# Residual trunk of feed-forward, state-space and gated depthwise-convolution sub-layers

A Trainium2 kernel in Tile, and a series of changes to it. Each change is traced through the code, then its result is given.

The kernel runs six residual sub-layers over an activation `x` that stays in SBUF. Each weight unit is loaded through rawp and split into a high and a low page; `mm3` issues three matmuls per product into PSUM. In `conv`, eight channel blocks are gated and convolved by taps on DVE, by taps on ACT and POOL, by both of these together, or by banded matmuls whose result goes through `c_d` to `cs[i]`. The generators in `queue` and the callbacks in `fin` interleave this work with the input matmuls, and `nk`, a shift taken from block 0, is added to every block before the sums for the normalisation. The framework derives all waits from the order in which the code accesses tiles, and tiles share the slots of their tag: 39 for pages, 5 for tmpp, 2 per tag in statp and 8 in PSUM.

## The inputs

The reference program's inputs, by name, type and shape:

~~~text
x: float32 [1, 512, 1024]
norm_pre: float32 [2, 3, 1024]
norm_post: float32 [2, 3, 1024]
ffn_w1: float32 [2, 2, 1024, 2816]
ffn_w3: float32 [2, 2, 1024, 2816]
ffn_w2: float32 [2, 2, 2816, 1024]
rel_bias: float32 [32, 48]
s5_w_in: float32 [1, 1024, 1024]
s5_a_re: float32 [1, 64, 64]
s5_a_im: float32 [1, 64, 64]
s5_log_dt: float32 [1, 64]
s5_b_re: float32 [1, 64, 64, 16]
s5_b_im: float32 [1, 64, 64, 16]
s5_c_re: float32 [1, 64, 16, 64]
s5_c_im: float32 [1, 64, 16, 64]
s5_d: float32 [1, 1024]
s5_w_glu: float32 [1, 1024, 1024]
s5_b_glu: float32 [1, 1024]
s5_w_out: float32 [1, 1024, 1024]
cv_w_in: float32 [1, 1024, 2048]
cv_b_in: float32 [1, 2048]
cv_dw: float32 [1, 31, 1024]
cv_dw_b: float32 [1, 1024]
cv_ln_g: float32 [1, 1024]
cv_ln_b: float32 [1, 1024]
cv_w_out: float32 [1, 1024, 1024]
cv_b_out: float32 [1, 1024]
gm_w_in: float32 [0, 1024, 4096]
gm_b_in: float32 [0, 4096]
gm_ln_g: float32 [0, 2048]
gm_ln_b: float32 [0, 2048]
gm_w_s: float32 [0, 8, 128, 128]
gm_b_s: float32 [0, 8, 128]
gm_w_out: float32 [0, 2048, 1024]
gm_b_out: float32 [0, 1024]
at_w_qkv: float32 [0, 1024, 9216]
at_w_out: float32 [0, 1024, 1024]
~~~

## The kernel

This version passes the check below. Parts that the changes do not touch are left out, as marked.

~~~python
from contextlib import ExitStack
import concourse.bass as bass
import concourse.tile as tile
from concourse import mybir
from concourse._compat import with_exitstack
F32 = mybir.dt.float32
F32R = mybir.dt.float32r
AF = mybir.ActivationFunctionType
ALU = mybir.AluOpType
P = 128
T = 512
NK = 8
NF = 22
EPS_SUM = 1024e-6
V_PRE, V_POST, V_BGLU, V_CBIN, V_DWB, V_LNG, V_LNB, V_CBOUT, V_DW = 0, 48, 96, 104, 120, 128, 136, 144, 152
CONV_W = 31
ND = 9
C_METHOD = "DGDGTTTX"
X_TAPS = 20
BUD_D = (5, 9, 9, 9, 18, 18)
BUD_G = (7, 7, 7, 7, 12, 12)
@with_exitstack
def trunk(ctx: ExitStack, tc: tile.TileContext, h, plan):
    nc = tc.nc
    PE, ACT, DVE, POOL = nc.tensor, nc.scalar, nc.vector, nc.gpsimd
    ctx.enter_context(tc.manual_schedule())
    cpool = ctx.enter_context(tc.tile_pool(name="cpool", bufs=1))
    pages = ctx.enter_context(tc.tile_pool(name="pages", bufs=39))
    rawp = ctx.enter_context(tc.tile_pool(name="rawp", bufs=3))
    statp = ctx.enter_context(tc.tile_pool(name="statp", bufs=2))
    tmpp = ctx.enter_context(tc.tile_pool(name="tmpp", bufs=5))
    psp = ctx.enter_context(tc.tile_pool(name="psp", bufs=8, space=bass.MemoryType.PSUM))
    count = [0]
    def nm(s):
        count[0] += 1
        return f"{s}{count[0]}"
    def page(dt=F32R):
        return pages.tile([P, 2, T], dt, tag="pg", name=nm("pg"))
    def flat(v):
        return v.rearrange("p a b -> p (a b)")
    def tmp():
        return tmpp.tile([P, T], F32, tag="tmp", name=nm("tmp"))
    def psum():
        return psp.tile([P, T], F32, tag="ps", name=nm("ps"))
    x = cpool.tile([P, NK, T], F32, name="x")
    vec = cpool.tile([P, h["vec"].shape[1]], F32, name="vec")
    gsc = cpool.tile([P, 96], F32, name="gsc")
    ones = cpool.tile([P, P], F32, name="ones")
    eps = cpool.tile([P, 1], F32, name="eps")
    lng = cpool.tile([P, 8], F32, name="lng")
    units = [h[name][i] for name, i in plan["units"]]
    NU = len(units)
# ... lines 53 to 55 left out
    def w_dma(n):
        while ptr["dma"] <= min(n, NU - 1):
            r = rawp.tile([P, 1024], F32, tag="raw", name=nm("raw"))
            nc.sync.dma_start(out=r, in_=units[ptr["dma"]])
            raws[ptr["dma"]] = r
            ptr["dma"] += 1
    def want(n):
        while ptr["split"] <= min(n, NU - 1):
            u = ptr["split"]
            w_dma(u)
            r = raws.pop(u)
            hi, lo = page(), page()
            hv, lv = hi.rearrange("p a b -> p (a b)"), lo.rearrange("p a b -> p (a b)")
            ACT.copy(hv, r)
            lo_engine[0].tensor_tensor(lv, r, hv.bitcast(F32), op=ALU.subtract)
            halves[u] = tuple(v.rearrange("p (k m) -> p k m", m=P) for v in (hv, lv))
            ptr["split"] += 1
            w_dma(u + 3)
    def mm3(out, u, s, xh, xl, start, stop):
        hi, lo = halves[u]
        PE.matmul(out, lhsT=hi[:, s, :], rhs=xh, start=start, stop=False)
        PE.matmul(out, lhsT=hi[:, s, :], rhs=xl, start=False, stop=False)
        PE.matmul(out, lhsT=lo[:, s, :], rhs=xh, start=False, stop=stop)
    def stat(acc):
        ps = psum()
        PE.matmul(ps[:, : acc.shape[1]], lhsT=ones, rhs=acc, start=True, stop=True)
        return ps[:, : acc.shape[1]]
    def rsqrt_steps(ps, y):
        n = y.shape[1]
        y0, u = tmp()[:, :n], tmp()[:, :n]
        ACT.activation(y0, ps, AF.Abs_reciprocal_sqrt, bias=eps)
        return [
            lambda: DVE.scalar_tensor_tensor(u, y0, -0.5, y0, op0=ALU.mult, op1=ALU.mult),
            lambda: DVE.scalar_tensor_tensor(u, ps, EPS_SUM, u, op0=ALU.add, op1=ALU.mult),
            lambda: DVE.scalar_tensor_tensor(y, u, 1.5, y0, op0=ALU.add, op1=ALU.mult),
        ]
    def rsqrt(ps, y):
        for f in rsqrt_steps(ps, y):
            f()
    def stat_tile():
        return statp.tile([P, T], F32, tag="acc", name=nm("acc"))
    def y_tile():
        return statp.tile([P, T], F32, tag="y", name=nm("y"))
    bg = {q: [] for q in "DEKTQP"}
    def pump(q, n=1):
        while n and bg[q]:
            if next(bg[q][0], StopIteration) is StopIteration:
                bg[q].pop(0)
            else:
                n -= 1
    def flush():
        while any(bg.values()):
            for q in "DEQKTP":
                pump(q)
    FULL = slice(0, T)
    HALVES = (slice(0, T // 2), slice(T // 2, T))
    def split_hi(k, cs, xn, pre, acc2):
        ACT.activation(xn[k][:, 0, cs], x[:, k, cs], AF.Copy, scale=gsc[:, pre + k : pre + k + 1])
        if k == 0:
            ACT.activation(acc2[:, cs], x[:, k, cs], AF.Square)
        else:
            sq = tmp()
            ACT.activation(sq[:, cs], x[:, k, cs], AF.Square)
            POOL.tensor_tensor(acc2[:, cs], acc2[:, cs], sq[:, cs], op=ALU.add)
    def split_lo(k, cs, xn, pre):
        g = gsc[:, pre + k : pre + k + 1]
        DVE.scalar_tensor_tensor(
            xn[k][:, 1, cs], x[:, k, cs], g, xn[k][:, 0, cs].bitcast(F32), op0=ALU.mult, op1=ALU.subtract
        )
    def entry_step(k, cs, xn, u0, ps4, outs=range(4)):
        for j in outs:
            mm3(ps4[j][:, cs], u0 + j, k, xn[k][:, 0, cs], xn[k][:, 1, cs], k == 0, k == NK - 1)
    def start(pre):
        xn = [page() for _ in range(NK)]
        acc2 = stat_tile()
        ps4 = [psum() for _ in range(4)]
        want(1)
        for k in range(NK):
# ... lines 134 to 142 left out
    def entry_norm(e):
        ps = stat(e["acc2"])
        e["y"] = y_tile()
        rsqrt(ps, e["y"])
    def proj(u0, nk, rhs, post, nl, pre, xn, bias=None, lead=None):
        acc, acc2 = stat_tile(), stat_tile()
        hp = [page(F32) for _ in range(4)]
        hs = [hp[m // 2][:, m % 2, :] for m in range(NK)]
        un = u0 + nk
        def unit(m, k):
            return u0 + (m * nk + k) // 8, (m * nk + k) % 8
        def product(m, k, ps, cs):
            u, s = unit(m, k)
            mm3(ps, u, s, rhs[k][:, 0, cs], rhs[k][:, 1, cs], k == 0, k == nk - 1)
        def evac(m, ps, cs):
            b = 0.0 if bias is None else bias[:, m : m + 1]
            if m == 0:
                ACT.activation(acc[:, cs], ps, AF.Square, bias=b)
            else:
                sq = tmp()
                ACT.activation(sq[:, cs], ps, AF.Square, bias=b)
                DVE.tensor_tensor(acc[:, cs], acc[:, cs], sq[:, cs], op=ALU.add)
        def copy(m, ps, cs):
            if bias is None:
                DVE.tensor_copy(hs[m][:, cs], ps)
            else:
                DVE.tensor_scalar(hs[m][:, cs], ps, bias[:, m : m + 1], None, op0=ALU.add)
        if lead is not None:
            want(unit(3, nk - 1)[0])
            ps4 = [psum() for _ in range(4)]
            for s in range(2 * nk + 2):
                ck = lead(s)
                if ck:
                    for m in range(4):
                        product(m, ck[1], ps4[m][:, ck[0]], ck[0])
            want(unit(4, nk - 1)[0])
            for m in range(4):
                evac(m, ps4[m], FULL)
                copy(m, ps4[m], FULL)
        pend = None
        for m in range(0 if lead is None else 4, NK - nl):
            ps = psum()
            for k in range(nk):
                if k == 0 or unit(m, k)[1] == 0:
                    want(min(unit(m, k)[0] + 2, un - 1))
                product(m, k, ps, FULL)
                if k == 1 and pend:
                    evac(*pend)
                    copy(*pend)
# ... lines 192 to 197 left out
        want(un - 1)
        if pre is not None:
            want(un + 2)
        ACT.preload_act_table(AF.Abs_reciprocal_sqrt)
        last = range(NK - nl, NK)
        A, B = HALVES
        n = T // 2
        y = y_tile()
        for m in last:
            ps = psum()[:, :n]
            for k in range(nk):
                product(m, k, ps, A)
            evac(m, ps, A)
            copy(m, ps, A)
        psb = {}
        for i, (m, k) in enumerate((m, k) for m in last for k in range(nk)):
            if i == 8:
                sa = stat(acc[:, A])
                if pre is not None:
                    want(un + 3)
                rsqrt(sa, y[:, A])
            if k == 0:
                psb[m] = psum()[:, :n]
            product(m, k, psb[m], B)
            if k == nk - 1 and m != NK - 1:
                evac(m, psb[m], B)
                copy(m, psb[m], B)
        pb = psb[NK - 1]
        todo = [(cs, k) for cs in HALVES for k in range(NK)]
        ps4 = [psum() for _ in range(4)] if pre is not None else None
        ts = {}
        def scaled(cs, k):
            ts[cs.start, k] = t = tmp()
            DVE.tensor_tensor(t[:, cs], hs[k][:, cs], y[:, cs], op=ALU.mult)
        def added(cs, k):
            t = ts.pop((cs.start, k))
            DVE.scalar_tensor_tensor(
                x[:, k, cs], t[:, cs], gsc[:, post + k : post + k + 1], x[:, k, cs], op0=ALU.mult, op1=ALU.add
            )
            if pre is not None:
                split_hi(k, cs, xn, pre, acc2)
            else:
                (nc.sync, nc.scalar)[k % 2].dma_start(out=h["out"][:, k, cs], in_=x[:, k, cs])
# ... lines 241 to 262 left out
        def evac(m, pa, pb):
            y = e["y"]
            a, b = tmp(), tmp()
            DVE.tensor_tensor(a, pa, y, op=ALU.mult)
            ACT.activation(a, a, AF.Silu)
            DVE.tensor_tensor(b, pb, y, op=ALU.mult)
            DVE.tensor_tensor(a, a, b, op=ALU.mult)
            t = page()
            ACT.copy(t[:, 0, :], a)
            DVE.tensor_tensor(t[:, 1, :], a, t[:, 0, :].bitcast(F32), op=ALU.subtract)
            g.append(t)
# ... lines 274 to 300 left out
    if any(k == "s5" for k, _ in plan["subs"]):
        drp = ctx.enter_context(tc.tile_pool(name="drp", bufs=1, space=bass.MemoryType.DRAM))
        tab_d = drp.tile([8, P, 3584], F32, name="tab_d")
        f_d = drp.tile([256, P], F32, name="f_d")
        u_d = drp.tile([8, P, T], F32, name="u_d")
        y_d = drp.tile([8, P, T], F32, name="y_d")
        m4 = cpool.tile([P, 32], F32, name="m4")
    def s5_params(tb, F):
# ... lines 309 to 315 left out
        def new():
            return free.pop()
        def tt(a, b, op, o=None):
            o = new() if o is None else o
            DVE.tensor_tensor(o, a, b, op=op)
            return o
        def ts(a, c, op, c2=None, op2=None, o=None):
            o = new() if o is None else o
            if op2 is None:
                DVE.tensor_scalar(o, a, c, None, op0=op)
            else:
                DVE.tensor_scalar(o, a, c, c2, op0=op, op1=op2)
            return o
        def stt(a, c, b, op, op2, o=None):
            o = new() if o is None else o
            DVE.scalar_tensor_tensor(o, a, c, b, op0=op, op1=op2)
            return o
        M, A, S = ALU.mult, ALU.add, ALU.subtract
        MAGIC = 12582912.0
        def rnd(v):
            ts(v, MAGIC, A, o=v)
            return ts(v, MAGIC, S, o=v)
        def give(*vs):
            free.extend(vs)
# ... lines 340 to 392 left out
        def cmul(a, b, o):
            t1, t2 = tt(a[0], b[0], M), tt(a[1], b[1], M)
            t3, t4 = tt(a[0], b[1], M), tt(a[1], b[0], M)
            tt(t1, t2, S, o=o[0])
            tt(t3, t4, A, o=o[1])
            give(t1, t2, t3, t4)
            return o
# ... lines 400 to 460 left out
    def s5_turn(tb):
        H = page(F32).rearrange("p r (q c) -> p r q c", c=16)
# ... lines 463 to 473 left out
        for i in range(8):
            E = page(F32).rearrange("p r (q c) -> p r q c", q=4)
# ... lines 476 to 488 left out
    def s5_in():
        M, A, S = ALU.mult, ALU.add, ALU.subtract
        def load(i):
            bt, fb = page(F32), page(F32)
            nc.sync.dma_start(out=flat(bt), in_=h["s5b"][i, :, :1024])
            for t in range(4):
                src = f_d[t * 64 + i * 8 : t * 64 + i * 8 + 8, :].rearrange("r c -> (r c)")
                nc.sync.dma_start(out=flat(fb)[32 * t : 32 * t + 32, :], in_=src.partition_broadcast(32))
            return bt, fb
# ... lines 498 to 510 left out
    def s5_ops(tb, F):
        M, A, S = ALU.mult, ALU.add, ALU.subtract
        Fv = F.rearrange("p (t i r q) -> p t i r q", t=4, i=8, r=2)
        quads = lambda z: z.rearrange("p (q k g) -> p q k g", q=4, k=4)
        def load(i):
            cb = page(F32)
            nc.sync.dma_start(out=flat(cb)[:, :640], in_=h["s5b"][i, :, 1024:])
            return flat(cb)[:, :640].rearrange("p (n q g) -> p n q g", n=5, q=4)
        def kernels(i, v, qm, bx, ps):
            for q in range(4):
                for r in range(2):
                    PE.matmul(
                        ps[:, q * P : q * P + P],
                        lhsT=bx[:, r, q * P : q * P + P],
                        rhs=qm[:, r, q].rearrange("p k g -> p (k g)"),
                        start=r == 0,
                        stop=r == 1,
                    )
            bg["T"].append(toeplitz(i, v, bx, ps))
            yield
        def toeplitz(i, v, bx, ps):
            mm = bx[:, 0, :]
            DVE.memset(mm, 0.0)
            mv, pv = quads(mm), quads(ps)
            for t in range(4):
                s = slice(32 * t, 32 * t + 32)
                DVE.tensor_copy(mv[s, :, t:4, :], pv[s, :, 0 : 4 - t, :])
                DVE.tensor_tensor(mv[s, :, t, :], mv[s, :, t, :], v[s, 4], op=A)
            nc.sync.dma_start(out=tab_d[i, :, 3072:3584], in_=mm)
            yield
        nxt = load(0)
        for i in range(8):
# ... lines 543 to 548 left out
            for r, (n0, n1) in enumerate((("ar", "nai"), ("nai", "nar"))):
                for o, ks in ((qm[:, r], slice(0, 4)), (q4[:, r].unsqueeze(2), slice(4, 5))):
                    nk = ks.stop - ks.start
                    t = (w, w2)[r][:, : 128 * nk].rearrange("p (q k g) -> p q k g", q=4, k=nk)
                    c0, c1 = (v[:, j].unsqueeze(2).to_broadcast([P, 4, nk, 32]) for j in (0, 1))
                    w0, w1 = (pows[n][:, :, ks].unsqueeze(3).to_broadcast([P, 4, nk, 32]) for n in (n0, n1))
                    eng = (DVE, POOL)[r]
                    eng.tensor_tensor(o, c0, w0, op=M)
                    eng.tensor_tensor(t, c1, w1, op=M)
                    eng.tensor_tensor(o, o, t, op=A)
            yield
            dst = tab_d[i, :, 1024:2048].rearrange("p (r q k g) -> p r q k g", r=2, q=4, k=4)
            for r in range(2):
                nc.sync.dma_start(
                    out=dst[:, r, :, 0:3].rearrange("p q k g -> p q (k g)"),
                    in_=qm[:, r, :, 1:4].rearrange("p q k g -> p q (k g)"),
                )
                nc.sync.dma_start(out=dst[:, r, :, 3], in_=q4[:, r])
            f0, f1 = (Fv[:, 3, i, r].unsqueeze(2).to_broadcast([P, 4, 32]) for r in range(2))
            t = w[:, :P].rearrange("p (q g) -> p q g", q=4)
# ... lines 569 to 574 left out
            for r in range(2):
                ACT.copy(quads(bx[:, r]), bb[:, r].unsqueeze(2).to_broadcast([P, 4, 4, 32]))
            bg["K"].append(kernels(i, v, qm, bx, psum()))
            yield
    def s5_prep():
        def params():
            p0, p1 = (flat(page(F32)) for _ in range(2))
            F, tb = p0[:, 640:896], {}
            for j, n in enumerate(("ar", "ai", "nar", "nai")):
                tb[n] = p0[:, 160 * j : 160 * j + 160].rearrange("p (q k) -> p q k", k=5)
            for j, n in enumerate(("er", "ei")):
                tb[n] = p1[:, 224 * j : 224 * j + 224].rearrange("p (j q) -> p j q", j=7)
            tb["turn"] = lambda: bg["E"].append(s5_turn(tb))
            yield from s5_params(tb, F)
            bg["Q"].append(s5_ops(tb, F))
            bg["P"].append(s5_in())
        bg["D"].append(params())
    def s5(e, post, pre):
        u0, xn = e["u"], e["xn"]
        M, A, D = ALU.mult, ALU.add, ALU.subtract
        tabs, wk, st, yf, yhl = {}, {}, {}, {}, {}
        yfp = [None] * 4
        quad = lambda v: v.rearrange("p (q c) -> p q c", q=4)
        def load(i, parts):
            if i > 7:
                return
            for a in parts:
                v = page(F32)
                n = 512 if a == 3 else 1024
                nc.sync.dma_start(out=flat(v)[:, :n], in_=tab_d[i, :, 1024 * a : 1024 * a + n])
                tabs.setdefault(i, {})[a] = v.rearrange("p r (q s) -> p r q s", q=4)
        def stack(i):
            if i > 7:
                return
            u, mu = tmp(), tabs[i][3]
            DVE.tensor_tensor(u, banks.pop(i), e["y"], op=M)
            nc.sync.dma_start(out=u_d[i], in_=u)
            src = u_d[i].rearrange("(q f) (t c) -> t f q c", q=4, t=4)
            for t in range(4):
                nc.sync.dma_start(out=mu[32 * t : 32 * t + 32, 1], in_=src[t])
        def inputs(i):
            p, mu = tabs[i][0], tabs[i][3]
            wk[i] = [quad(psum()) for _ in range(2)]
            for r, b in enumerate(wk[i]):
                for j in range(4):
                    PE.matmul(b[:, j, :], lhsT=p[:, r, j, :], rhs=mu[:, 1, j, :], start=True, stop=True)
        def turn(i):
            b0, b1 = wk[i]
            c, s = tabs[i][2][:, 0], tabs[i][2][:, 1]
            X, Y = (page(F32).rearrange("p r (q c) -> p r q c", q=4) for _ in range(2))
# ... lines 625 to 629 left out
            POOL.tensor_tensor(X[:, 1], X[:, 1], Y[:, 1], op=D)
            cf = tmp()
            POOL.memset(quad(cf)[:, :, 0:1], 0.0)
            ACT.copy(quad(cf)[:, :, 1:], m4[:, 4 * i : 4 * i + 4].unsqueeze(2).to_broadcast([P, 4, P - 1]))
            wk[i] = X, Y, cf
        def scan(i):
# ... lines 636 to 642 left out
            S = page(F32).rearrange("p r (q c) -> p r q c", q=4)
# ... lines 644 to 647 left out
        def back(i):
            X, Y, cf = wk.pop(i)
            S = st[i]
            n = P - 1
            c, s = (tabs[i][2][:, r, :, :n] for r in range(2))
            DVE.tensor_tensor(S[:, 1, :, 1:], Y[:, 0, :, :n], s, op=M)
            POOL.tensor_tensor(S[:, 1, :, 1:], S[:, 1, :, 1:], Y[:, 1, :, :n], op=A)
            DVE.tensor_tensor(X[:, 0, :, :n], Y[:, 0, :, :n], c, op=M)
            DVE.tensor_tensor(S[:, 0, :, 1:], X[:, 0, :, :n], X[:, 1, :, :n], op=D)
        def outputs(i):
            p, q, E, mu = (tabs[i][a] for a in range(4))
            del tabs[i]
            S = st.pop(i)
            ps = psum()
            for j in range(4):
                o = ps[:, j * P : j * P + P]
                PE.matmul(o, lhsT=mu[:, 0, j, :], rhs=mu[:, 1, j, :], start=True, stop=False)
                PE.matmul(o, lhsT=q[:, 0, j, :], rhs=S[:, 0, j, :], start=False, stop=False)
                PE.matmul(o, lhsT=q[:, 1, j, :], rhs=S[:, 1, j, :], start=False, stop=True)
            ys = tmp()
            ACT.activation(ys, ps, AF.Gelu_apprx_tanh)
            dst = y_d[i].rearrange("(q f) (t c) -> t f q c", q=4, t=4)
            for t in range(4):
                nc.sync.dma_start(out=dst[t], in_=quad(ys[32 * t : 32 * t + 32, :]))
            if i % 2 == 0:
                yfp[i // 2] = page(F32)
            yf[i] = yfp[i // 2][:, i % 2, :]
            nc.sync.dma_start(out=yf[i], in_=y_d[i])
        def parts(i):
            if i < 0:
                return
            t = page()
            ACT.copy(t[:, 0, :], yf[i])
            DVE.tensor_tensor(t[:, 1, :], yf[i], t[:, 0, :].bitcast(F32), op=D)
            yhl[i] = t
        banks = {j: e["ps"][j] for j in range(4)}
        def win(j, norm=False):
            want(u0 + j + 1)
            banks[j] = psum()
            for k in range(NK):
                mm3(banks[j], u0 + j, k, xn[k][:, 0, :], xn[k][:, 1, :], k == 0, k == NK - 1)
                if norm and k == 4:
                    entry_norm(e)
        g0 = u0 + 8
        g4 = []
        def glu_step(k):
            if k < 0:
                return
            if k == 0:
                g4.extend(psum() for _ in range(4))
            for j in range(4):
                mm3(g4[j], g0 + j, k, yhl[k][:, 0, :], yhl[k][:, 1, :], k == 0, k == NK - 1)
# ... lines 700 to 717 left out
        for i in range(1, 8):
# ... lines 719 to 724 left out
            stack(i + 3)
            back(i - 1)
            scan(i)
            if i == 2:
# ... lines 729 to 731 left out
        parts(5)
        back(7)
        glu_step(5)
        outputs(7)
# ... lines 736 to 741 left out
        def gate(j, ps):
            sg = tmp()
            ACT.activation(sg, ps, AF.Sigmoid, bias=vec[:, V_BGLU + j : V_BGLU + j + 1])
            DVE.tensor_tensor(sg, sg, yf[j], op=M)
            t = page()
            ACT.copy(t[:, 0, :], sg)
            DVE.tensor_tensor(t[:, 1, :], sg, t[:, 0, :].bitcast(F32), op=D)
            z.append(t)
        want(g0 + 4)
        for j in range(4):
            gate(j, g4[j])
        for j in range(4, 8):
            want(g0 + j + 1)
            ps = psum()
            for k in range(NK):
                mm3(ps, g0 + j, k, yhl[k][:, 0, :], yhl[k][:, 1, :], k == 0, k == NK - 1)
            gate(j, ps)
        return proj(u0 + 16, NK, z, post, 2, pre, [page() for _ in range(NK)])
    if any(k == "conv" for k, _ in plan["subs"]):
        drc = ctx.enter_context(tc.tile_pool(name="drc", bufs=1, space=bass.MemoryType.DRAM))
        z_d = drc.tile([8, P, T], F32, name="z_d")
        c_d = drc.tile([8, P, T], F32, name="c_d")
    def conv(e, post, pre):
        u0, xn = e["u"], e["xn"]
        M, A, S = ALU.mult, ALU.add, ALU.subtract
        nat = lambda v: v.rearrange("p (c t) -> p t c", t=4)
        per = lambda v: v.rearrange("p (t c) -> p t c", t=4)
        quad = lambda v: v.rearrange("p (q c) -> p q c", q=4)
        cp = [page(F32) for _ in range(4)]
        cs = [cp[i // 2][:, i % 2, :] for i in range(NK)]
        sums, kp = page(F32), page(F32)
        s1, s2, nk = sums[:, 0, :], sums[:, 1, :], kp[:, 0, :]
        zs, ops = {}, {}
        queue = {"D": [], "G": []}
        fin = []
        def dw(i, w):
            return vec[:, V_DW + 31 * i + w : V_DW + 31 * i + w + 1]
        def gate(i, pa, pb):
            y = e["y"]
            a, b = tmp(), tmp()
            DVE.tensor_tensor(b, pb, y, op=M)
            ACT.activation(b, b, AF.Sigmoid, bias=vec[:, V_CBIN + 8 + i : V_CBIN + 9 + i])
            DVE.tensor_tensor(a, pa, y, op=M)
            bi = vec[:, V_CBIN + i : V_CBIN + i + 1]
            if C_METHOD[i] == "T":
                DVE.scalar_tensor_tensor(a, a, bi, b, op0=A, op1=M)
                nc.sync.dma_start(out=z_d[i], in_=a)
                z = pages.tile([P, 4, P + 8], F32, tag="pg", name=nm("pg"))
                POOL.memset(z[:, :, 0:8], 0.0)
                src = z_d[i].rearrange("(q f) (t c) -> t f q c", q=4, t=4)
                for t in range(4):
                    nc.sync.dma_start(out=z[32 * t : 32 * t + 32, :, 8:], in_=src[t])
                zs[i] = z
                return
            z = flat(page(F32))
            POOL.memset(z[:, 0:32], 0.0)
            DVE.scalar_tensor_tensor(nat(z[:, 32:544]), per(a), bi, per(b), op0=A, op1=M)
            n = {"D": CONV_W, "G": 0, "X": X_TAPS}[C_METHOD[i]]
            fp = flat(page(F32)) if n else None
            f = [fp[:, :T], fp[:, T:]] if n else None
            if n:
                queue["D"].append(taps_dve(i, z, n, f))
            if n < CONV_W:
                queue["G"].append(taps_pool(i, z, n, f))
        def total(i, a, b, eng):
            eng.tensor_tensor(per(cs[i]), nat(a), nat(b), op=A)
            fin.append(lambda: shifted(i))
        def taps_dve(i, z, n, acc):
            last = n < CONV_W
            for w in range(n):
                v = z[:, 2 + w : 2 + w + T]
                a = acc[w % 2]
                if w == 0 and last:
                    DVE.scalar_tensor_tensor(nat(a), nat(v), dw(i, w), per(nk), op0=M, op1=A)
                elif w == 0:
                    DVE.tensor_scalar(a, v, dw(i, w), None, op0=M)
                elif w == 1:
                    DVE.tensor_scalar(a, v, dw(i, w), vec[:, V_DWB + i : V_DWB + i + 1], op0=M, op1=A)
                else:
                    DVE.scalar_tensor_tensor(a, v, dw(i, w), a, op0=M, op1=A)
                yield
            if last:
                DVE.tensor_tensor(acc[0], acc[0], acc[1], op=A)
            else:
                total(i, acc[0], acc[1], DVE)
            yield
        def taps_pool(i, z, n, part):
            gp, hp = flat(page(F32)), flat(page(F32))
            acc, free = gp[:, :T], [gp[:, T:], hp[:, :T], hp[:, T:]]
            for w in range(n, CONV_W):
                v = z[:, 2 + w : 2 + w + T]
                if w == n:
                    b = vec[:, V_DWB + i : V_DWB + i + 1] if n == 0 else 0.0
                    ACT.activation(acc, v, AF.Identity, scale=dw(i, w), bias=b)
                else:
                    a = free[w % 3]
                    ACT.activation(a, v, AF.Copy, scale=dw(i, w))
                    if w < CONV_W - 1 or n:
                        POOL.tensor_tensor(acc, acc, a, op=A)
                    else:
                        total(i, acc, a, POOL)
                yield
            if n:
                fin.append(lambda: total(i, acc, part[0], DVE))
        def shifted(i):
            if i == 0:
                ps = psum()
                PE.matmul(ps, lhsT=ones, rhs=cs[0], start=True, stop=True)
                ACT.activation(nk, ps, AF.Copy, scale=-1.0 / P)
                fin.append(lambda: sums_of(0))
            else:
                sums_of(i)
        seen = []
        def sums_of(i):
            if C_METHOD[i] == "T":
                DVE.scalar_tensor_tensor(cs[i], cs[i], vec[:, V_DWB + i : V_DWB + i + 1], nk, op0=A, op1=A)
            elif C_METHOD[i] != "X":
                DVE.tensor_tensor(cs[i], cs[i], nk, op=A)
            if not seen:
                ACT.activation(s2, cs[i], AF.Square)
            else:
                sq = tmp()
                ACT.activation(sq, cs[i], AF.Square)
                DVE.tensor_tensor(s1, cs[seen[0]] if len(seen) == 1 else s1, cs[i], op=A)
                DVE.tensor_tensor(s2, s2, sq, op=A)
            seen.append(i)
        def operators(i):
            t = C_METHOD[:i].count("T")
            op = []
            for a in range(5):
                v = flat(page(F32))
                n = min(1024, 4 * ND * P - 1024 * a)
                nc.sync.dma_start(out=v[:, :n], in_=h["toep"][t, :, 1024 * a : 1024 * a + n])
                op += [v[:, P * d : P * d + P] for d in range(n // P)]
            ops[i] = op
        def banded(i):
            z, op = zs.pop(i), ops.pop(i)
            ps = psum()
            for q in range(4):
                for d in range(ND):
                    PE.matmul(
                        ps[:, q * P : q * P + P],
                        lhsT=op[ND * q + d],
                        rhs=z[:, q, 8 - d : 8 - d + P],
                        start=d == 0,
                        stop=d == ND - 1,
                    )
            c = tmp()
            ACT.copy(c, ps)
            dst = c_d[i].rearrange("(q f) (t c) -> t f q c", q=4, t=4)
            for t in range(4):
                nc.sync.dma_start(out=dst[t], in_=quad(c[32 * t : 32 * t + 32, :]))
            nc.sync.dma_start(out=cs[i], in_=c_d[i])
            fin.append(lambda: shifted(i))
        def step(kind, n):
            while n and queue[kind]:
                if next(queue[kind][0], StopIteration) is StopIteration:
                    queue[kind].pop(0)
                else:
                    n -= 1
        def finish():
            now, fin[:] = list(fin), []
            for f in now:
                f()
        tt = [i for i in range(NK) if C_METHOD[i] == "T"]
        pend = None
        want(u0 + 7)
        for i in range(2, NK):
            want(u0 + 2 * i + 1)
            pa, pb = psum(), psum()
            for j, ps in enumerate((pa, pb)):
                for k in range(NK):
                    mm3(ps, u0 + 2 * i + j, k, xn[k][:, 0, :], xn[k][:, 1, :], k == 0, k == NK - 1)
                    if i == 2 and j == 0 and k == 4:
                        entry_norm(e)
            want(u0 + 2 * i + 3)
            if i == 2:
                ACT.preload_act_table(AF.Sigmoid)
                for n in range(2):
                    gate(n, e["ps"][2 * n], e["ps"][2 * n + 1])
            else:
                gate(*pend)
            pend = i, pa, pb
            if i in tt:
                operators(i)
            finish()
            step("D", BUD_D[i - 2])
            step("G", BUD_G[i - 2])
            if i - 2 in tt:
                banded(i - 2)
        gate(*pend)
        want(u0 + 16 + 3)
        for i in (6, 7):
            if i in tt:
                banded(i)
        while queue["D"] or queue["G"]:
            step("D", 2)
            step("G", 1)
        while fin:
            finish()
        ACT.preload_act_table(AF.Abs_reciprocal_sqrt)
        p1, p2 = stat(s1), stat(s2)
        q, v, y0, w = tmp(), tmp(), tmp(), tmp()
        yp = page(F32)
        y, my = yp[:, 0, :], yp[:, 1, :]
        for cs_ in HALVES:
            ACT.activation(q[:, cs_], p1[:, cs_], AF.Square, scale=1.0 / 32)
            DVE.tensor_tensor(v[:, cs_], p2[:, cs_], q[:, cs_], op=S)
            ACT.activation(y0[:, cs_], v[:, cs_], AF.Abs_reciprocal_sqrt, bias=eps)
        ACT.preload_act_table(AF.Silu)
        def newton(c):
            return [
                lambda: DVE.scalar_tensor_tensor(w[:, c], y0[:, c], -0.5, y0[:, c], op0=M, op1=M),
                lambda: DVE.scalar_tensor_tensor(w[:, c], v[:, c], EPS_SUM, w[:, c], op0=A, op1=M),
                lambda: DVE.scalar_tensor_tensor(y[:, c], w[:, c], 1.5, y0[:, c], op0=A, op1=M),
                lambda: DVE.scalar_tensor_tensor(my[:, c], p1[:, c], 1.0 / 1024, y[:, c], op0=M, op1=M),
            ]
        for f in newton(HALVES[0]):
            f()
        side = newton(HALVES[1])
        rhs = [page() for _ in range(NK)]
        todo = [(c, k) for c in HALVES for k in range(NK)]
        def lead(s):
            if s < len(todo):
                c, k = todo[s]
                DVE.tensor_tensor(cs[k][:, c], cs[k][:, c], y[:, c], op=M)
                if side:
                    side.pop(0)()
                DVE.tensor_tensor(cs[k][:, c], cs[k][:, c], my[:, c], op=S)
                ACT.activation(
# ... lines 972 to 982 left out
    for k in range(NK):
        nc.sync.dma_start(out=x[:, k, :], in_=h["x"][:, k, :])
        if k == 0:
            w_dma(1)
    w_dma(2)
    DVE.memset(ones, 1.0)
    DVE.memset(eps, EPS_SUM)
    for i, (lay, sub) in enumerate([(a, b) for a in range(2) for b in range(3)]):
# ... lines 991 to 1002 left out
    for i, (kind, idx) in enumerate(subs):
        pre = subs[i + 1][1] * 8 if i + 1 < len(subs) else None
        post = 48 + idx * 8
        if kind == "ffn":
            e = ffn(e, post, pre)
        elif kind == "s5":
            e = s5(e, post, pre)
        else:
            e = conv(e, post, pre)
def lay_out(inputs, subs):
# ... lines 1013 to 1015 left out
    def cols(v):
        return v.reshape(-1, P).T
    def square(w):
        return np.ascontiguousarray(w.reshape(-1, P, w.shape[1] // P, P).transpose(2, 1, 0, 3)).reshape(-1, P, 1024)
    for kind, idx in subs:
        i, s = divmod(idx, 3)
        if kind == "ffn":
# ... lines 1023 to 1027 left out
            units += [(f"w13_{idx}", n) for n in range(44)] + [(f"w2_{idx}", n) for n in range(22)]
        elif kind == "s5":
            for n in ("w_in", "w_glu", "w_out"):
                h["s5_" + n] = square(a["s5_" + n][0])
                units += [("s5_" + n, m) for m in range(8)]
            two = lambda v: v[0].reshape(32, 2, 64).transpose(1, 2, 0).reshape(P, 32)
            dt = np.broadcast_to(a["s5_log_dt"][:, :, None], (1, 64, 64))
            h["s5p"] = np.concatenate([two(a["s5_a_re"]), two(a["s5_a_im"]), two(dt)], 1)
# ... lines 1036 to 1053 left out
                [bt.transpose(2, 1, 0, 3).reshape(8, P, 1024), nat.transpose(2, 1, 0, 3).reshape(8, P, 640)], 2
            )
            h["ident"] = np.eye(P, dtype=np.float32)
        else:
            w = square(a["cv_w_in"][0]).reshape(2, 8, P, 1024)
            h["cv_w_in"] = np.ascontiguousarray(w.transpose(1, 0, 2, 3)).reshape(16, P, 1024)
            h["cv_w_out"] = square(a["cv_w_out"][0])
            units += [("cv_w_in", m) for m in range(16)] + [("cv_w_out", m) for m in range(8)]
            toep = np.zeros((NK, 4, 32, 4, ND, 4, 32), np.float32)
            taps = a["cv_dw"][0].reshape(CONV_W, NK, 4, 32)
            f = np.arange(32)
            for dl in range(ND):
                for t in range(4):
                    for t2 in range(4):
                        w = 30 - (4 * dl + t2 - t)
                        if 0 <= w < CONV_W:
                            toep[:, t, f, :, dl, t2, f] = taps[w].transpose(2, 0, 1)
            toep = toep.reshape(NK, P, 4 * ND * P)
            h["toep"] = toep[[i for i in range(NK) if C_METHOD[i] == "T"]]
    parts = [cols(a["norm_pre"].reshape(-1)), cols(a["norm_post"].reshape(-1))]
    parts += [cols(a[n][0]) for n in ("s5_b_glu", "cv_b_in", "cv_dw_b", "cv_ln_g", "cv_ln_b", "cv_b_out")]
    parts.append(a["cv_dw"][0].reshape(CONV_W, NK, P).transpose(2, 1, 0).reshape(P, NK * CONV_W))
    h["vec"] = np.ascontiguousarray(np.concatenate(parts, 1))
    xt = a["x"][0].reshape(T // 4, 4, NK, P).transpose(3, 2, 1, 0)
    h["x"] = np.ascontiguousarray(xt).reshape(P, NK, T)
    return h, {"units": units, "subs": subs}
SUBS = [("ffn", 0), ("s5", 1), ("ffn", 2), ("ffn", 3), ("conv", 4), ("ffn", 5)]
def kernel(**inputs):
    import numpy as np
    import concourse.bacc as bacc
    from concourse.bass_utils import run_bass_kernel_spmd
    arrays, plan = lay_out(inputs, SUBS)
    nc = bacc.Bacc("TRN2", target_bir_lowering=False, num_devices=1)
    h = {n: nc.dram_tensor(n, v.shape, mybir.dt.from_np(v.dtype), kind="ExternalInput").ap() for n, v in arrays.items()}
    h["out"] = nc.dram_tensor("out", (P, NK, T), F32, kind="ExternalOutput").ap()
    with tile.TileContext(nc) as tc:
        trunk(tc, h, plan)
# ... lines 1091 to 1094 left out
~~~

## The check

Each version is built for the chip and then run in the instruction-level simulator with its race detector on. The run must end, and the outputs must be finite and agree with the reference within bounds. A version can fail by a data race (a PSUM bank conflict among them), a semaphore race, a deadlock, NaN or inf, wrong values, a read of memory that it has not written, or a refusal by the build. The simulator fills memory that was never written with NaN and refuses most reads of bytes that still belong to an earlier tile. Tile gives a tile its slot at its first write; tiles of one tag take their slots in the order in which the code first writes them, while other ready work may be reordered; a deadlock over slots is found when the kernel is built.

## Change 1, to the kernel above

This one passes the check and is taken as given; a later change starts from it.

~~~diff
--- before.py
+++ after.py
@@ -811,7 +811,7 @@
             for w in range(n):
                 v = z[:, 2 + w : 2 + w + T]
                 a = acc[w % 2]
-                if w == 0 and last:
+                if w == 0 and i == NK - 1:
                     DVE.scalar_tensor_tensor(nat(a), nat(v), dw(i, w), per(nk), op0=M, op1=A)
                 elif w == 0:
                     DVE.tensor_scalar(a, v, dw(i, w), None, op0=M)
@@ -820,7 +820,7 @@
                 else:
                     DVE.scalar_tensor_tensor(a, v, dw(i, w), a, op0=M, op1=A)
                 yield
-            if last:
+            if n < CONV_W:
                 DVE.tensor_tensor(acc[0], acc[0], acc[1], op=A)
             else:
                 total(i, acc[0], acc[1], DVE)
~~~

## Change 2, on top of change 1

~~~diff
--- before.py
+++ after.py
@@ -15,10 +15,9 @@
 V_PRE, V_POST, V_BGLU, V_CBIN, V_DWB, V_LNG, V_LNB, V_CBOUT, V_DW = 0, 48, 96, 104, 120, 128, 136, 144, 152
 CONV_W = 31
 ND = 9
-C_METHOD = "DGDGTTTX"
-X_TAPS = 20
-BUD_D = (5, 9, 9, 9, 18, 18)
-BUD_G = (7, 7, 7, 7, 12, 12)
+C_TAPS = (31, 0, 16, None, None, None, None, 20)
+BUD_D = (6, 9, 9, 16, 16, 16)
+BUD_G = (7, 7, 7, 13, 13, 13)
 @with_exitstack
 def trunk(ctx: ExitStack, tc: tile.TileContext, h, plan):
     nc = tc.nc
@@ -769,8 +768,7 @@
         quad = lambda v: v.rearrange("p (q c) -> p q c", q=4)
         cp = [page(F32) for _ in range(4)]
         cs = [cp[i // 2][:, i % 2, :] for i in range(NK)]
-        sums, kp = page(F32), page(F32)
-        s1, s2, nk = sums[:, 0, :], sums[:, 1, :], kp[:, 0, :]
+        nk = stat_tile()
         zs, ops = {}, {}
         queue = {"D": [], "G": []}
         fin = []
@@ -783,7 +781,7 @@
             ACT.activation(b, b, AF.Sigmoid, bias=vec[:, V_CBIN + 8 + i : V_CBIN + 9 + i])
             DVE.tensor_tensor(a, pa, y, op=M)
             bi = vec[:, V_CBIN + i : V_CBIN + i + 1]
-            if C_METHOD[i] == "T":
+            if C_TAPS[i] is None:
                 DVE.scalar_tensor_tensor(a, a, bi, b, op0=A, op1=M)
                 nc.sync.dma_start(out=z_d[i], in_=a)
                 z = pages.tile([P, 4, P + 8], F32, tag="pg", name=nm("pg"))
@@ -796,7 +794,7 @@
             z = flat(page(F32))
             POOL.memset(z[:, 0:32], 0.0)
             DVE.scalar_tensor_tensor(nat(z[:, 32:544]), per(a), bi, per(b), op0=A, op1=M)
-            n = {"D": CONV_W, "G": 0, "X": X_TAPS}[C_METHOD[i]]
+            n = C_TAPS[i]
             fp = flat(page(F32)) if n else None
             f = [fp[:, :T], fp[:, T:]] if n else None
             if n:
@@ -807,7 +805,6 @@
             eng.tensor_tensor(per(cs[i]), nat(a), nat(b), op=A)
             fin.append(lambda: shifted(i))
         def taps_dve(i, z, n, acc):
-            last = n < CONV_W
             for w in range(n):
                 v = z[:, 2 + w : 2 + w + T]
                 a = acc[w % 2]
@@ -848,25 +845,32 @@
                 ps = psum()
                 PE.matmul(ps, lhsT=ones, rhs=cs[0], start=True, stop=True)
                 ACT.activation(nk, ps, AF.Copy, scale=-1.0 / P)
-                fin.append(lambda: sums_of(0))
-            else:
-                sums_of(i)
+                have.append(0)
+            fin.append(lambda: sums_of(i)) if i == 0 or not have else sums_of(i)
+        have = []
         seen = []
         def sums_of(i):
-            if C_METHOD[i] == "T":
+            if not have:
+                fin.append(lambda: sums_of(i))
+                return
+            if C_TAPS[i] is None:
                 DVE.scalar_tensor_tensor(cs[i], cs[i], vec[:, V_DWB + i : V_DWB + i + 1], nk, op0=A, op1=A)
-            elif C_METHOD[i] != "X":
+            elif i < NK - 1:
                 DVE.tensor_tensor(cs[i], cs[i], nk, op=A)
-            if not seen:
-                ACT.activation(s2, cs[i], AF.Square)
-            else:
-                sq = tmp()
-                ACT.activation(sq, cs[i], AF.Square)
-                DVE.tensor_tensor(s1, cs[seen[0]] if len(seen) == 1 else s1, cs[i], op=A)
-                DVE.tensor_tensor(s2, s2, sq, op=A)
-            seen.append(i)
+            sq = tmp()
+            ACT.activation(sq, cs[i], AF.Square)
+            seen.append((cs[i], sq))
+        def add_sums():
+            if not ps12:
+                ps12.extend((psum(), psum()))
+            while seen:
+                first, last = not added, len(added) == NK - 1
+                for ps, v in zip(ps12, seen.pop(0)):
+                    PE.matmul(ps, lhsT=ones, rhs=v, start=first, stop=last)
+                added.append(0)
+        ps12, added = [], []
         def operators(i):
-            t = C_METHOD[:i].count("T")
+            t = C_TAPS[:i].count(None)
             op = []
             for a in range(5):
                 v = flat(page(F32))
@@ -903,9 +907,10 @@
             now, fin[:] = list(fin), []
             for f in now:
                 f()
-        tt = [i for i in range(NK) if C_METHOD[i] == "T"]
+        banks = [i for i in range(NK) if C_TAPS[i] is None]
         pend = None
         want(u0 + 7)
+        operators(banks[0])
         for i in range(2, NK):
             want(u0 + 2 * i + 1)
             pa, pb = psum(), psum()
@@ -922,25 +927,26 @@
             else:
                 gate(*pend)
             pend = i, pa, pb
-            if i in tt:
-                operators(i)
             finish()
             step("D", BUD_D[i - 2])
             step("G", BUD_G[i - 2])
-            if i - 2 in tt:
-                banded(i - 2)
+            if i - 1 in banks:
+                banded(i - 1)
+                if i < NK - 1:
+                    operators(i)
         gate(*pend)
         want(u0 + 16 + 3)
-        for i in (6, 7):
-            if i in tt:
-                banded(i)
         while queue["D"] or queue["G"]:
             step("D", 2)
             step("G", 1)
+            if len(added) < 5:
+                finish()
+                add_sums()
         while fin:
             finish()
+            add_sums()
         ACT.preload_act_table(AF.Abs_reciprocal_sqrt)
-        p1, p2 = stat(s1), stat(s2)
+        p1, p2 = ps12
         q, v, y0, w = tmp(), tmp(), tmp(), tmp()
         yp = page(F32)
         y, my = yp[:, 0, :], yp[:, 1, :]
@@ -1069,7 +1075,7 @@
                         if 0 <= w < CONV_W:
                             toep[:, t, f, :, dl, t2, f] = taps[w].transpose(2, 0, 1)
             toep = toep.reshape(NK, P, 4 * ND * P)
-            h["toep"] = toep[[i for i in range(NK) if C_METHOD[i] == "T"]]
+            h["toep"] = toep[[i for i in range(NK) if C_TAPS[i] is None]]
     parts = [cols(a["norm_pre"].reshape(-1)), cols(a["norm_post"].reshape(-1))]
     parts += [cols(a[n][0]) for n in ("s5_b_glu", "cv_b_in", "cv_dw_b", "cv_ln_g", "cv_ln_b", "cv_b_out")]
     parts.append(a["cv_dw"][0].reshape(CONV_W, NK, P).transpose(2, 1, 0).reshape(P, NK * CONV_W))
~~~

The change replaces C_METHOD by C_TAPS, moves the banded work earlier, and sums cs[i] and its squares by matmuls into ps12. Two things are to be checked: whether the sq tiles held in seen until add_sums leave tmpp slots that later tmp() writes can get without a deadlock, and whether part[0] of block 2 is complete before total reads it.

`finish()` at i = 6 writes nk, then makes sq tiles for blocks 1 and 4; at i = 7 it makes those for 3, 0 and 5. (`if not have` had deferred block 3.) Those five fill tmpp before any `add_sums`. Next come c of `banded(6)` and a, b of `gate(7)`. The Trainium skill's "TensorE: Matmul & The Clock Gate" states that matmuls run in program order. Between the 36 matmuls of `banded(6)` and those of `add_sums`, PE has nothing to issue, and the first five pairs read finished tiles. Block 7's `pa` and `pb`, the banded ps and `ps12` take five of 8 PSUM slots. The sq slots therefore come free without c, and no circle closes.

Block 0 yields 32 times on "D" and block 2 yields 17: 49, within 6 + 9 + 9 + 16 + 16 = 56 by i = 6. On "G", 31 + 15 yields precede the append of `total`; budgets reach 34 at i = 5 and 47 at i = 6, and `step("D")` runs first. `finish()` at i = 7 emits `total` after the add completing `part[0]`.

Verdict: it passes the check.

Result: the version passed the check.

## Change 3, on top of change 2

~~~diff
--- before.py
+++ after.py
@@ -768,7 +768,8 @@
         quad = lambda v: v.rearrange("p (q c) -> p q c", q=4)
         cp = [page(F32) for _ in range(4)]
         cs = [cp[i // 2][:, i % 2, :] for i in range(NK)]
-        nk = stat_tile()
+        sums, kp = page(F32), page(F32)
+        s1, s2, nk = sums[:, 0, :], sums[:, 1, :], kp[:, 0, :]
         zs, ops = {}, {}
         queue = {"D": [], "G": []}
         fin = []
~~~

The change takes nk from half of a pages tile kp instead of from stat_tile(), and declares a second page, sums, with views s1 and s2. Two things are to be checked: whether nothing reads s1 or s2, which no instruction writes, and whether the 39 slots of pages hold kp beside the other live pages of conv without a deadlock.

In the printed code as changed, the views s1 and s2 appear only where they are declared: `sums_of` collects `(cs[i], sq)` in `seen`, and `p1, p2 = ps12` replaces the sums they held. `sums` is neither written nor read, and a tile takes a slot at its first write, so it takes none.

kp is first written by `ACT.activation(nk, ps, ...)` in `finish()` at i = 6 and last read by `sums_of(6)` in the first round of the drain loop. At the write, the pages with accesses still to come are 8 of xn, 4 for units u0 + 14 and u0 + 15, 3 of cp, 4 of block 2 (z, fp, gp, hp), z of block 5 and its 5 operator pages. With kp that is 26 of 39.

Later points need fewer. After `banded(5)`, the operators of block 6 replace those of block 5, and z and hp of block 2 are finished. In the drain loop 8 weight pages, 4 of cp, 4 of block 7 and kp make 17. No first write needs a slot that only later work frees.

Verdict: it passes the check.

Result: the version passed the check.

## Change 4, on top of change 2

~~~diff
--- before.py
+++ after.py
@@ -845,14 +845,11 @@
                 ps = psum()
                 PE.matmul(ps, lhsT=ones, rhs=cs[0], start=True, stop=True)
                 ACT.activation(nk, ps, AF.Copy, scale=-1.0 / P)
-                have.append(0)
-            fin.append(lambda: sums_of(i)) if i == 0 or not have else sums_of(i)
-        have = []
+                fin.append(lambda: sums_of(0))
+            else:
+                sums_of(i)
         seen = []
         def sums_of(i):
-            if not have:
-                fin.append(lambda: sums_of(i))
-                return
             if C_TAPS[i] is None:
                 DVE.scalar_tensor_tensor(cs[i], cs[i], vec[:, V_DWB + i : V_DWB + i + 1], nk, op0=A, op1=A)
             elif i < NK - 1:
~~~

The change drops the have list and its guards, so that shifted(i) calls sums_of(i) directly for every block but block 0. Two things are to be checked: whether all eight blocks still enter seen exactly once before ps12 is read, and whether shifted(0) has written nk before any sums_of(i) reads it.

`shifted(i)` is appended once per block: by `total` for blocks 0, 1, 2 and 7, by `banded` for 3 to 6. Block 0 defers to `sums_of(0)`, the others call `sums_of(i)` at once, and each call makes one `seen.append`. The loop `while fin:` drains everything before `p1, p2 = ps12`. All eight blocks enter once, so this place holds.

nk is written by one line, `ACT.activation(nk, ps, AF.Copy, scale=-1.0 / P)` in `shifted(0)`. Block 0's `total` is reached on the 32nd resumption of `taps_dve`. `BUD_D` gives 6 + 9 + 9 = 24 through i = 4, so `total` falls in `step("D", 16)` at i = 5 and `shifted(0)` in `finish()` at i = 6.

Block 3 is ahead of that. At i = 4, `banded(3)` appends `shifted(3)`. At i = 5, `finish()` stands before `step`, and `sums_of(3)` gives nk to `DVE.scalar_tensor_tensor`. nk is a `stat_tile()` without any write, so the bytes it reads still belong to an earlier "acc" tile. On a chip, block 3 would be shifted by stale statistics.

Verdict: it reads memory that it has not written, or goes out of bounds.

Result: the version read memory that it had not written, or went out of bounds.

~~~text
RuntimeError: Attempt to read data for sbuf tensor acc1549_10668 (id: 1325) accessed memory that's potentially conflicting with
  - acc1406_9533 (line 95, id: 1197)
~~~
